# A change to a kernel

A Trainium2 kernel in raw Bass. Each change is traced through the code before it is run; then its result is given, and at the end why.

## The inputs

From the reference program:

~~~python
D_MODEL = 1024
BATCH = 1
SEQ = 1024
DEPTH = 1
DEC_BATCH = 8
DEC_SEQ = 1
PAST_LEN = 1024
PAGE_SIZE = 128
HEAD_DIM = 64
A_HEADS = 8
A_KV_HEADS = 4
A_GROUP = A_HEADS // A_KV_HEADS
D_ATTN = A_HEADS * HEAD_DIM
IDX_HEADS = 8
IDX_DIM = 64
TOPK_MAX = 256
Q_BLOCK = 128
N_BUCKETS = 32
MAX_DISTANCE = 128
H_HEADS = 8
H_KEY = 64
H_VAL = 64
D_HKEY = H_HEADS * H_KEY
D_HGRN = H_HEADS * H_VAL
HG_CHUNK = 64
D_MIX = D_ATTN + D_HGRN
EPS = 1e-6
SPLIT_WIDTHS = (D_ATTN, A_KV_HEADS * HEAD_DIM, A_KV_HEADS * HEAD_DIM, D_ATTN,
                IDX_HEADS * IDX_DIM, IDX_HEADS, IDX_DIM,
                D_HKEY, D_HKEY, D_HGRN, D_HGRN)
D_IN = sum(SPLIT_WIDTHS)
kernel_name = 'hymba_dsa_hgrn2_step'
F32 = jnp.float32
_drawn_inputs = setup_inputs
def setup_inputs(seed: int = 0) -> dict:
    key = jax.random.key(seed)
    ks = jax.random.split(key, 16)
    n_pages = PAST_LEN // PAGE_SIZE
    n_pool = (DEC_BATCH * n_pages * 5) // 4
    nrm = jax.random.normal
    page_table = jax.random.permutation(ks[0], n_pool)[:DEC_BATCH * n_pages]
    page_table = page_table.reshape(DEC_BATCH, n_pages).astype(jnp.int32)
    return {
        'x_prompt': nrm(ks[1], (BATCH, SEQ, D_MODEL), F32),
        'x_sample': nrm(ks[2], (DEC_BATCH, DEC_SEQ, D_MODEL), F32),
        'cache_k': nrm(ks[3], (DEPTH, n_pool, PAGE_SIZE, A_KV_HEADS, HEAD_DIM), F32),
        'cache_v': nrm(ks[4], (DEPTH, n_pool, PAGE_SIZE, A_KV_HEADS, HEAD_DIM), F32),
        'cache_ik': nrm(ks[5], (DEPTH, n_pool, PAGE_SIZE, IDX_DIM), F32),
        'state_hgrn': 0.5 * nrm(ks[6], (DEPTH, DEC_BATCH, H_HEADS, H_KEY, H_VAL), F32),
        'page_table': page_table,
        'rel_bias': 0.5 * nrm(ks[7], (N_BUCKETS, A_HEADS), F32),
        'ln_g': 1.0 + 0.1 * nrm(ks[8], (DEPTH, D_MODEL), F32),
        'w_in': nrm(ks[9], (DEPTH, D_MODEL, D_IN), F32) * D_MODEL ** -0.5,
        'q_norm_g': 1.0 + 0.1 * nrm(ks[10], (DEPTH, HEAD_DIM), F32),
        'k_norm_g': 1.0 + 0.1 * nrm(ks[11], (DEPTH, HEAD_DIM), F32),
        'hgrn_lb': nrm(ks[12], (DEPTH + 1, D_HKEY), F32),
        'hgrn_norm_g': 1.0 + 0.1 * nrm(ks[13], (DEPTH, H_VAL), F32),
        'w_out': nrm(ks[14], (DEPTH, D_MIX, D_MODEL), F32) * D_MIX ** -0.5,
    }
def setup_inputs(seed=0):
    import zlib
    import numpy as np
    out = dict(_drawn_inputs(seed))
    spreads = {}
    factors = {'rel_bias': 3.125, 'q_norm_g': 8.0}
    for name, (base, spread) in spreads.items():
        noise = np.random.default_rng([zlib.crc32(name.encode()), seed]).standard_normal(out[name].shape)
        drawn = base * np.exp(spread * noise) if base else spread * noise
        out[name] = __import__('jax').numpy.asarray(drawn.astype(out[name].dtype))
    for name, factor in factors.items():
        out[name] = (out[name] * factor).astype(out[name].dtype)
    return out
~~~

## The kernel

This version passes the check below. Parts that the changes do not touch are left out, as marked.

~~~python
import numpy as np
import concourse.bass as bass
from concourse import mybir
from contextlib import ExitStack
F32 = mybir.dt.float32
F32R = mybir.dt.float32r
BF16 = mybir.dt.bfloat16
F16 = mybir.dt.float16
I32 = mybir.dt.int32
ACT = mybir.ActivationFunctionType
ALU = mybir.AluOpType
AX = mybir.AxisListType
P = 128
D = 1024
KC = D // P
# ... lines 16 to 37 left out
def rows(i):
    return P if i < NT else SB
CHUNKS = [(0, 384), (384, 384), (768, 264)]
# ... lines 41 to 85 left out
GROUPS = {6: [0], 7: [1], 8: [2], 9: [3], 10: [4], 11: [5], 12: [6], 13: [7, 8], 14: [9], 15: [10], 16: [11]}
ITEMS_AT = {n: [4 * g + x for g in gs for x in range(4)] for n, gs in GROUPS.items()}
# ... lines 88 to 115 left out
def hymba_step(nc, x_prompt, x_sample, w_main, w_ix, cache_kt, cache_v, cache_ikt, state, pages,
# ... lines 117 to 119 left out
    with ExitStack() as ctx:
        cur = [16512]
# ... lines 122 to 125 left out
        def sb(name, shape, dt=F32):
            off = cur[0]
            cur[0] += (size(shape, dt) + 31) // 32 * 32
            assert cur[0] <= 229344, (name, cur[0])
            return at(name, shape, dt, off)
        def over(start, *parts):
            out = []
            for name, shape, dt in parts:
                out.append(at(name, shape, dt, start))
                start += (size(shape, dt) + 31) // 32 * 32
            out.append(start)
            return out
# ... lines 138 to 142 left out
        IDN = sb("ident", [P])
# ... lines 144 to 149 left out
        STAT = sb("x_stats", [4, NT + 1])
        LG = sb("ln_gain", [KC])
# ... lines 152 to 177 left out
        E8B = sb("row_select_b", [BR], BF16)
        IWC = sb("index_weight_col", [1])
        WSEL = sb("index_weight_sel", [SB])
        HMT = sb("head_mask_tmp", [SB])
        MX = sb("row_max", [8])
        NB = sb("neg_max", [8])
        RS = sb("row_sum", [2, 8])
        RI = sb("row_sum_inv", [8])
        MN = sb("ho_sample_stats", [3])
        SMS = sb("softmax_sample", [4])
        SN = sb("new_key_scores", [AH])
        UT = sb("bias_by_distance", [UL])
        XR0 = cur[0]
        XH = sb("xT_high", [KC, TT], F32R)
        XL = sb("xT_low", [KC, TT], F32R)
        QS, KA, KB, _ = over(XR0, ("qT_stack", [AH, TT], F32R), ("kT_high", [KVH, TT], F32R),
                             ("kT_low", [KVH, TT], F32R))
        WR = sb("w_raw", [2, 4, UW])
        W0 = cur[0]
        QRS, KRS, _ = over(W0 - 4096, ("q_rows_sample", [512], F32), ("k_rows_sample", [KVH, 2, HD], F32))
        KP = [over(W0 - 8192 + 4096 * x, (f"page_keys_{x}", [2, 512], F32))[0] for x in range(4)]
        VP = [over(W0 + o, (f"page_values_{x}", [NPG, UW], F32))[0] for x, o in enumerate((8192, 24576, -8192, 0))]
        WH = sb("w_high", [2, KC, UW], F32R)
        WL = sb("w_low", [2, KC, UW], F32R)
        S0T, VBT, QHP, _e = over(W0 + 8192, ("state_in", [SB, NG, HD], F32), ("v_spread", [SB, NG, HD], F32),
                                 ("hq_padded", [SB * NG, BR], F32))
        OSM, _ = over(W0 + 16384, ("out_by_head", [SB, UW], F32))
        assert _e <= cur[0]
        S0 = cur[0]
        SC = sb("scores", [SCW])
        SCS = sb("scores_sample", [PAST + 32])
        R0_ = cur[0]
        RB = sb("relu", [2, T])
        XB, _e = over(S0, ("x_rows", [6, D], F32))
        assert _e <= cur[0]
        MSK, = over(S0, ("mask", [SCW], BF16))[:1]
        HOR, HGR, HOSM, _e = over(S0 + SCW * 2, ("ho_in", [2, 512], F32), ("hgate_in", [2, 512], F32),
                                  ("ho_sample", [HD], F32))
        assert _e <= S0 + SCW * 4
        QR, KR, _ = over(S0 + SCW * 2, ("q_rows", [2, 512], F32), ("k_rows", [2, KVH, 2, HD], F32))
        SQ, _ = over(S0 + SCW * 2, ("square", [512], F32))
        XRS, YST, _ = over(S0 + SCW * 4, ("x_res", [2, UW], F32), ("y_rows", [2, UW], F32))
        MSKS, PTP, _e = over(S0 + SCW * 4, ("mask_sample", [PAST + 16], BF16), ("prob_T", [NPG, BR], F32))
        assert _e <= R0_, (_e, R0_)
        FB, QB, _ = over(R0_, ("decay_log", [T], F32), ("hq", [T], F32))
        PSM, _ = over(cur[0], ("prob_sample", [PAST + 4], F32))
        JK0 = cur[0]
        JK = sb("flag", [PAST + 8], F16)
        CU = sb("flag_count", [PAST + 8], F16)
        IKT2, _ = over(R0_, ("index_keys_T2", [PAST], F32))
        JA, _ = over(JK0, ("square_junk", [D], BF16))
        AGR, _ = over(JK0, ("agate_in", [2, 512], F32))
        I0 = cur[0]
        IQS = sb("iqT_stack", [IH, T - 2 * P], F32R)
        IA = sb("ikT_high_low", [T], F32R)
        IB = sb("ikT_low_high", [T], F32R)
        XB2, _ = over(I0 + IH // 2 * (T - 2 * P) * 4, ("x_rows_2", [3, D], F32))
        def x_buf(i):
            return XB[:, i, :] if i < 6 else XB2[:, i - 6, :]
        HV, HK, QI, ATB, HO, _e = over(I0, ("hv", [NT + 1, 512], F32), ("hk", [T], F32), ("q_decayed", [T], F32),
                               ("intra", [2, 2, P], F32), ("ho_rows", [NT, P], F32))
        QD, _ = over(_e - NT * P * 4, ("q_decayed_ref", [T], F32))
        assert _e <= cur[0], (_e, cur[0])
        AO, PB, _e = over(I0, ("attn_out", [NT + 1, 512], F32), ("prob", [3, T], F32))
        QPD, JKS, CUS, _ = over(I0, ("q_padded", [2, SB, BR], F32), ("flag_sample", [PAST + 8], F16),
                                ("flag_count_sample", [PAST + 8], F16))
# ... lines 244 to 249 stand in the diff
        KT = sb("k_ref", [NT * SUB * 10])
        KTN = sb("k_rows_h", [2, P])
        INM = sb("intra_mask", [2, P])
        BM = sb("pair_mask", [P])
        ST_OFF = cur[0]
        ST = sb("hgrn_state", [NG, P])
        TMP = sb("state_add", [2, P])
        RM = sb("scan_keep", [T], BF16)
        IXT, IKN, _e = over(H0, ("ix_T", [TT], F32), ("ik_rows", [NT + 1, HD], F32))
        IKT, _e = over(_e, ("index_keys_T", [3, PAST], F32))
        assert _e <= H0 + 8192 + 10240 + 1024
        IQP, _ = over(ST_OFF + 2048, ("iq_padded", [4, BR], F32))
        RSM, _e = over(H0, ("relu_sample", [PAST + 1], F32))
        BRAW, = over(R0_, ("bias_raw", [AH, NEAR], F32))[:1]
        BL, = over(R0_, ("bias_low", [AH, NEAR], F32R))[:1]
        VT, BH, PTS, _e = over(H0, ("values_T", [NT, UW], F32), ("bias_high", [AH, NEAR], F32R),
                               ("pT", [2, NT, P], F32))
        assert _e <= cur[0], (_e, cur[0])
        PSA = ctx.enter_context(nc.psum_tensor("psum", [P, 8 * 512], F32))
        def ps(bank, n=512, r=P, r0=0, o=0):
            return PSA[r0:r, bank * 512 + o:bank * 512 + o + n]
        d_q = nc.dram_tensor("q_spill", [TT, 512], F32).ap()
        d_k = nc.dram_tensor("k_spill", [TT, UW], F32).ap()
        d_ho = nc.dram_tensor("ho_spill", [TT, 512], F32).ap()
        d_gh = nc.dram_tensor("hgate_spill", [TT, 512], F32).ap()
        d_ga = nc.dram_tensor("agate_spill", [TT, 512], F32).ap()
        d_hv = nc.dram_tensor("hv_spill", [SB, 512], F32)
        d_ut = nc.dram_tensor("bias_spill", [AH, UL], F32)
        d_ao = nc.dram_tensor("attn_sample_spill", [SB, 512], F32).ap()
        class Sems(dict):
            def __missing__(self, name):
                self[name] = sem(name)
                return self[name]
        s = Sems()
        block = ctx.enter_context(nc.Block())
        def bc(ap, n):
            return bass.AP(ap.tensor, ap.offset, list(ap.ap) + [[0, n]])
        def rep(ap, n):
            return bass.AP(ap.tensor, ap.offset, [ap.ap[0], [0, n]] + list(ap.ap[1:]))
        def f(ap):
            return ap.bitcast(F32)
        def x_rows(i):
            return x_prompt[0, i * P:(i + 1) * P, :] if i < NT else x_sample[:, 0, :]
        OH, REL, _ = over(ST_OFF, ("bucket_of_distance", [UL], F32), ("rel_bias", [AH], F32))
        def row0(i):
            return min(i, NT) * P
        ALLS = [sum(1 for g in range((NT + 1) * len(STG_UNITS)) if g % 4 == x) * 16 for x in range(4)]
        QOUT = [sum(1 for g in range((NT + 1) * (STG_UNITS.index(UNITS.index(("q", 1))) + 1)) if g % 4 == x) * 16
                for x in range(4)]
        NA = NT * AH
        SIDE = {-1: [("queries", 0)], 0: [("new_key", 0)], HGRN_AT: [("hgrn", 0)],
                SOFT_AT + 4: [("probs_T", 0)], SOFT_AT + 5: [("prob_new", 0)]}
        for n in range(2 * SB):
            SIDE.setdefault(KEYS_AT[n], []).append(("keys", n))
            if n % SB == SB - 1:
                SIDE[KEYS_AT[n]].append(("logits", n // SB))
        for r, m in enumerate(ROUNDS_AT):
            SIDE.setdefault(m, []).append(("round", EARLY + r))
        SIDE[ROUNDS_AT[-1]].append(("sample_mask", 0))
        for c, m in enumerate(MASK_AT):
            SIDE.setdefault(m, []).append(("mask", c))
        for b in range(SB):
            SIDE.setdefault(VALUES_AT[b], []).append(("values", b))
        for m, v in HIGH_AT.items():
            SIDE.setdefault(m, []).append(("weights", v))
        for x, m in enumerate(MIX_AT):
# ... lines 316 to 350 left out
        def load_rows(sp, i):
# ... lines 352 to 360 left out
            sp.dma_start(KR[:, sl, :, 0, :], d_k[row0(i):row0(i) + P, :].rearrange("t (h d) -> t h d", d=HD))\
                .then_inc(s[f"qk_rows_in{sl}"], 16)
            sp.dma_start(QR[:, sl, :], d_q[row0(i):row0(i) + P, :]).then_inc(s[f"qk_rows_in{sl}"], 16)
# ... lines 364 to 416 left out
        def sp_tail(sp):
# ... lines 418 to 431 left out
            def load_mix(x):
# ... lines 433 to 435 left out
                for dst, src in ((HOR, d_ho), (HGR, d_gh), (AGR, d_ga)):
                    sp.dma_start(dst[0:rows(i), x % 2, :], src[row0(i):row0(i) + rows(i), :])\
# ... lines 438 to 443 left out
            def load_res(y):
                ge(sp, s["y_ready"], y - 1)
                sp.dma_start(XRS[0:rows(ORDER[OUTS[y][1]]), y % 2, :], y_part(y, x_prompt, x_sample))\
                    .then_inc(s[f"residual_in{y % 2}"], 16)
            def store_y(y):
                sp.wait_ge(s["y_ready"], y + 1)
                sp.dma_start(y_part(y, y_prompt, y_sample), YST[0:rows(ORDER[OUTS[y][1]]), y % 2, :])\
# ... lines 451 to 525 left out
        def gp_tail(gp, link):
# ... lines 527 to 545 left out
            def gain(x):
                r = rows(ORDER[x])
# ... lines 548 to 550 left out
            def gated(x):
                i = ORDER[x]
                r = rows(i)
# ... lines 554 to 589 left out
        def mix_high(act, x):
            i = ORDER[x]
            for h in range(2):
                act.wait_ge(s["mix_transposed"], 2 * x + h + 1)
                src = ps(5 + h).rearrange("p (k t) -> p k t", t=P)[:, :, 0:rows(i)]
                act.activation(XH[:, 4 * h:4 * h + 4, row0(i):row0(i) + rows(i)], src, ACT.Copy)\
                    .then_inc(s["mix_high_ready"], 1)
        def act_tail(act, link, high_w):
# ... lines 598 to 627 left out
            for m in range(NA + 1):
# ... lines 629 to 644 left out
                for side in SIDE.get(m1, ()) if m1 >= 0 else ():
# ... lines 646 to 719 left out
        def dve_tail(dve, link):
            def mix_rows(x):
                i = ORDER[x]
                r, sl = rows(i), x % 2
# ... lines 724 to 729 left out
            def mix_low(x):
                i = ORDER[x]
                c = slice(row0(i), row0(i) + rows(i))
                for h in range(2):
                    dve.wait_ge(s["mix_high_ready"], 2 * x + h + 1)
                    src = ps(5 + h).rearrange("p (k t) -> p k t", t=P)[:, :, 0:rows(i)]
                    dve.tensor_tensor(XL[:, 4 * h:4 * h + 4, c], src, f(XH[:, 4 * h:4 * h + 4, c]), ALU.subtract)\
                        .then_inc(s["mix_low_ready"], 1)
            def add_residual(y):
                r = rows(ORDER[OUTS[y][1]])
# ... lines 740 to 744 left out
            def sample(kind, b):
# ... lines 746 to 785 left out
                elif kind == "probs_T":
                    dve.wait_ge(s["sample_probs_transposed"], 1)
                    dve.tensor_copy(PTP[:, :, :].rearrange("p g n -> p (g n)"), ps(6)).then_inc(s["sample_probs_T_ready"], 1)
                    dve.tensor_scalar(DG[0:BR, :], IDN[0:BR, 0:BR], PSM[0:BR, PAST:PAST + 1], None, ALU.mult)\
# ... lines 790 to 801 left out
            for m in range(NA + 3):
# ... lines 803 to 819 left out
                for side in SIDE.get(m1, ()) if m1 >= 0 else ():
# ... lines 821 to 835 left out
        def pe_build(pe, i):
# ... lines 837 to 840 left out
            for j in range(KVH):
                last = pe.transpose(ps(2, P, o=j * P), KR[:, i % 2, j, :, :].rearrange("p a d -> p (a d)"), IDN[:, :])
            last.then_inc(s["k_rows_transposed"], 1)
            ge(pe, s["q_built"], i)
            for j in range(4):
                last = pe.transpose(ps(3, P, o=j * P), QR[:, i % 2, j * P:(j + 1) * P], IDN[:, :])
            last.then_inc(s["q_rows_transposed"], 1)
        def pe_tail(pe):
# ... lines 849 to 877 left out
            def transposes(m):
# ... lines 879 to 884 left out
                for b in range(tile(m) + 1):
                    last = pe.transpose(ps(4, P, o=b * P), PB[:, m % 3, b * P:(b + 1) * P], IDN[:, :])
# ... lines 887 to 900 left out
            def mix(x):
                i = ORDER[x]
                r = rows(i)
# ... lines 904 to 907 left out
                for h in range(2):
                    ge(pe, s["mix_low_ready"], 2 * x + h - 1)
                    for k in range(4):
                        src = (HOR[0:r, x % 2, k * P:(k + 1) * P] if h else AO[0:r, i, k * P:(k + 1) * P])
                        last = pe.transpose(ps(5 + h, r, o=k * P), src, IDN[0:r, 0:r])
                    last.then_inc(s["mix_transposed"], 1)
            def out(y):
# ... lines 915 to 923 left out
                for k in range(KC):
                    for a, ww in ((XH, WH), (XL, WH), (XH, WL)):
                        last = pe.matmul(ps(OBANK[y], UW, rows(i)), a[:, k, row0(i):row0(i) + rows(i)], ww[:, sl, k, :],
                                         start=k == 0 and a is XH and ww is WH, stop=k == KC - 1 and ww is WL)
                last.then_inc(s["out_done"], 1)
            def sample(kind, b):
                if kind == "queries":
                    pe.wait_ge(s["sample_qk_normed"], 1)
                    pe.wait_ge(s["intra_copied"], NT * NG)
                    for j in range(4):
                        last = pe.transpose(ps(6, SB, o=8 * j), QRS[0:SB, j * P:(j + 1) * P], IDN[0:SB, 0:SB])
# ... lines 935 to 967 left out
                elif kind == "probs_T":
                    pe.wait_ge(s["sample_probs_ready"], 1)
                    for g in range(NPG):
                        last = pe.transpose(ps(6, BR, o=g * BR), PSM[0:BR, g * P:(g + 1) * P], IDN[0:BR, 0:BR])
# ... lines 972 to 1002 left out
            for m in range(NA):
# ... lines 1004 to 1008 left out
                for side in SIDE.get(m, ()):
# ... lines 1010 to 1017 left out
        def _(sp):
            def load_x(g):
                for i in range(3 * g, 3 * g + 3):
                    sp.dma_start(x_buf(i)[0:rows(i)], x_rows(i)).then_inc(s[f"x_in{i}"], 16)
            load_x(0)
            sp.dma_start(IDN[:, :], c_ident).then_inc(s["ident_in"], 16)
            load_weights(sp, 0)
            sp.dma_start(LG[:, :], bass.AP(ln_g.tensor, 0, [[1, P], [P, KC]]), allow_slow_non_contiguous=True).then_inc(s["gain_in"], 16)
# ... lines 1026 to 1047 left out
            for u in range(3, NU):
# ... lines 1049 to 1052 left out
                for q, (v, form, i, c) in enumerate(jobs(u)):
# ... lines 1054 to 1062 left out
                    if kind in STAGED:
                        ge(sp, s["job_copied"], n + 1)
                        dst = {"gh": d_gh, "ga": d_ga, "q": d_q, "k": d_k}.get(kind)
# ... lines 1066 to 1068 left out
                        else:
                            dst = dst[row0(i):row0(i) + rows(i), a * UW:(a + 1) * UW]
                        sp.dma_start(dst, STG[0:rows(i), staged % 4, :]).then_inc(s[f"rows_out{staged % 4}"], 16)
# ... lines 1072 to 1083 left out
        def _(gp):
# ... lines 1085 to 1155 left out
            for u in range(2, NU):
# ... lines 1157 to 1176 left out
                for n in range(JOB0[u], JOB0[u + 1]):
                    for event in EVENTS.get(n, ()):
# ... lines 1179 to 1181 left out
        def _(act):
# ... lines 1183 to 1187 left out
            def squares(i):
                r = rows(i)
                act.wait_ge(s[f"x_in{i}"], 16)
                ge(act, s["x_squares_ready"], i)
                act.activation(JA[0:r, :], x_buf(i)[0:r], ACT.Square,
                               accum_out=STAT[0:r, 0, i:i + 1]).then_inc(s["x_squares_ready"], 1)
            def high_x(c, ks):
                t0, cw = CHUNKS[c]
                for k in ks:
                    act.wait_ge(s["x_transposed"], KC * c + k + 1)
                    act.activation(XH[:, k, t0:t0 + cw], ps(4 + k % 4, cw), ACT.Copy, scale=LG[:, k:k + 1])\
# ... lines 1199 to 1262 left out
            def evac(unit, q):
# ... lines 1264 to 1268 left out
                r = rows(i) if form == "N" else P
                if kind == "iq":
                    t0, cw = CHUNKS[c]
                    lo, hi = max(2 * P - t0, 0), min(T - t0, cw)
                    j = 2 * a + i
                    dst = slice(t0 + lo - 2 * P, t0 + hi - 2 * P)
# ... lines 1275 to 1284 left out
                elif kind == "ix":
                    t0, cw = CHUNKS[c]
                    hi = min(T - t0, cw)
                    act.activation(IXT[0:XW, t0:t0 + cw], ps(bank, cw, XW), ACT.Copy)
                    act.activation(IA[0:HD, t0:t0 + hi], ps(bank, hi, HD), ACT.Copy)
                    last = act.activation(IB[HD:P, t0:t0 + hi], ps(bank, hi, HD), ACT.Copy)
                elif kind == "hg":
                    t0, cw = CHUNKS[c]
                    hi = min(T - t0, cw)
# ... lines 1294 to 1299 left out
                    last = act.activation(dst[:, t0:t0 + hi], ps(bank, hi), fn)
# ... lines 1301 to 1316 left out
            def index_rows():
# ... lines 1318 to 1320 left out
                for g, (lo, hi) in enumerate(((0, 5), (5, NT), (NT, NT + 1))):
                    act.wait_ge(s["index_rows_transposed"], min(g, 1) + 1)
                    r = rows(lo)
# ... lines 1324 to 1335 left out
            def constants():
# ... lines 1337 to 1339 left out
                act.activation(IDB[:, :], IDN[:, :], ACT.Copy)
                act.activation(E8B[0:8, :], E8[0:8, :], ACT.Copy)
                act.activation(TRI[:, :], TRF[:, :], ACT.Copy).then_inc(s["init_act"], 1)
                act.activation(LB[:, :], OML[:, :], ACT.Sigmoid).then_inc(s["init_act"], 1)
            act.wait_ge(s["init_dve"], 1)
            act.activation(RI[:, 0:1], CNT[:, 0:1], ACT.Square)
            for i in range(3):
                squares(i)
            high_w(0)
            for i in range(3, 6):
                squares(i)
            act.wait_ge(s["gain_in"], 16)
            high_x(0, range(KC))
            high_w(1)
            for i in range(6, NT + 1):
                squares(i)
            for u in (0, *range(2, NU)):
                if 1 < u < NU - 1:
                    high_w(u + 1)
                for q in range(len(jobs(u))):
                    n = JOB0[u] + q
                    evac(u, q)
                    if n < 4:
                        high_x(1 + n // 2, range(4 * (n % 2), 4 * (n % 2) + 4))
                    if n == 4:
                        high_w(2)
                    if n == KEYS_ROWS_AT:
                        index_rows()
                    if n == JOB0[2]:
                        constants()
                    for m in ITEMS_AT.get(n, ()):
                        index_relu(m)
                    if n == SAMPLE_SUM_AT:
                        act.wait_ge(s["early_outputs_stored"], 32)
                        act.wait_ge(s["sample_index_done"], 4)
                        act.activation(RSM[0:BR, :], ps(4, PAST + 1, BR), ACT.Relu).then_inc(s["sample_index_relu"], 1)
                    if u - 1 in HGU and q == 1:
                        prep_log(HGU.index(u - 1))
                    for event in EVENTS.get(n, ()):
                        chunk(*event)
                    if n == BIAS_AT:
                        act_bias(act)
                    if n in BUILD_AT:
                        if n == JOB0[NU] - 1:
                            act.activation(RI[:, 0:1], IDN[:, 0:1], ACT.Exp)
                        act_query_tile(act, BUILD_AT[n])
                if u - 1 in HGU:
                    prep_exp(HGU.index(u - 1))
            act_tail(act, link, high_w)
        @block.vector
        def _(dve):
            chain = [0]
            def link(ins):
                chain[0] += 1
                ins.then_inc(s["dve_chain"], 1)
                dve.wait_ge(s["dve_chain"], chain[0])
            dve.memset(STAT[:, 0, :], 1.0)
            dve.memset(SQK[:, 0, :, :], 1.0)
            dve.memset(CNT[:, :], 0.0)
            dve.memset(U[:, :], 0).then_inc(s["init_dve"], 1)
            dve.wait_ge(s["init_dve"], 1)
            def x_roots(g):
                c = slice(3 * g, 3 * g + 3)
                dve.wait_ge(s["x_squares_ready"], 3 * g + 3)
                x, y, tmp = STAT[:, 1, c], STAT[:, 3, c], STAT[:, 2, c]
                link(dve.tensor_scalar(x, STAT[:, 0, c], 1.0 / D, EPS, ALU.mult, ALU.add))
                link(dve.tensor_scalar(y.bitcast(I32), x.bitcast(I32), -0.5, 1597463007.0, ALU.mult, ALU.add))
                for n in range(3):
                    link(dve.tensor_tensor(tmp, y, y, ALU.mult))
# ... lines 1409 to 1418 stand in the diff
                    dve.wait_ge(s["x_high_ready"], KC * c + k + 1)
                    dve.scalar_tensor_tensor(XL[:, k, t0:t0 + cw], ps(4 + k % 4, cw), LG[:, k:k + 1],
                                             f(XH[:, k, t0:t0 + cw]), ALU.mult, ALU.subtract).then_inc(s["x_low_ready"], 1)
            def constants():
                dve.wait_ge(s["const_in"], CONSTS_IN)
                dve.tensor_copy(BITI[:, :], BITF[:, :])
                dve.tensor_tensor(OML[:, :], LBR[:, 0, :], LBR[:, 1, :], ALU.subtract).then_inc(s["init_dve"], 1)
                dve.wait_ge(s["init_act"], 2)
                dve.tensor_scalar(OML[:, :], LB[:, :], -1.0, 1.0, ALU.mult, ALU.add).then_inc(s["lb_terms_ready"], 1)
                dve.tensor_scalar(NOML[:, :], LB[:, :], 1.0, -1.0, ALU.mult, ALU.add).then_inc(s["lb_terms_ready"], 1)
            def low_index(n, u, i, c):
                t0, cw = CHUNKS[c]
                dve.wait_ge(s["job_copied"], n + 1)
                if u == UIX:
                    hi = min(T - t0, cw)
                    for stack in (IB[0:HD, t0:t0 + hi], IA[HD:P, t0:t0 + hi]):
                        last = dve.tensor_tensor(stack, ps(BANK[n], hi, HD), f(IA[0:HD, t0:t0 + hi]), ALU.subtract)
                else:
                    lo, hi = max(2 * P - t0, 0), min(T - t0, cw)
                    j = 2 * UNITS[u][1] + i
                    dst = slice(t0 + lo - 2 * P, t0 + hi - 2 * P)
                    dve.tensor_tensor(IQS[HD:P, 2 * j, dst], ps(BANK[n], hi - lo, HD, o=lo), f(IQS[0:HD, 2 * j, dst]),
                                      ALU.subtract)
                    last = dve.tensor_tensor(IQS[0:HD, 2 * j + 1, dst], ps(BANK[n], hi - lo, P, HD, lo),
                                             f(IQS[HD:P, 2 * j + 1, dst]), ALU.subtract)
                last.then_inc(s["index_low_ready"], 1)
            def add_scores(m):
                t, h = ITEMS[m]
                w = P * (t + 1)
                sc = SC[:, SC0[t]:SC0[t] + w]
                dve.wait_ge(s["index_relu_ready"], m + 1)
                if h == 0:
                    ins = dve.tensor_scalar(sc, RB[:, m % 2, 0:w], IW[:, t, h:h + 1], None, ALU.mult)
                else:
                    dve.wait_ge(s["index_scores_added"], m)
                    ins = dve.scalar_tensor_tensor(sc, RB[:, m % 2, 0:w], IW[:, t, h:h + 1], sc, ALU.mult, ALU.add)
                ins.then_inc(s["index_scores_added"], 1)
            def index_weights():
                dve.wait_ge(s["index_weights_spread"], 1)
                dve.wait_ge(s["const_in"], CONSTS_IN)
                link(dve.tensor_tensor(HMT[0:BR, :], ps(7, IH, BR), HM[0:BR, 0:8], ALU.mult))
                link(dve.reduce_sum(IWC[0:BR, :], HMT[0:BR, :], axis=AX.X))
                dve.tensor_scalar(WSEL[0:BR, :], HM[0:BR, 8:16], IWC[0:BR, 0:1], None, ALU.mult)\
                    .then_inc(s["index_weights_selected"], 1)
            def sample_scores():
                dve.wait_ge(s["sample_index_summed"], 1)
                dve.tensor_copy(SCS[0:SB, 0:PAST + 1], ps(4, PAST + 1, SB)).then_inc(s["sample_index_ready"], 1)
            def search():
                dve.wait_ge(s["index_scores_causal"], 6)
                count(lambda k: 0.0, ALU.is_ge, chain[0])
                chain[0] += 6
                link(dve.tensor_scalar(XM[:, 0:6], CNT[:, 0:6], float(TOPK), -1.0, ALU.is_lt, ALU.mult))
            tiles = [(t - 2, SC[:, SC0[t]:SC0[t] + P * (t + 1)], P * (t + 1)) for t in range(2, NT)]
            def count(threshold, op, done):
                for k, sc, w in tiles:
                    dve.tensor_scalar(JK[:, 0:w], sc, threshold(k), None, op, ALU.add,
                                      accum_out=CNT[:, k:k + 1]).then_inc(s["dve_chain"], 1)
                    dve.wait_ge(s["dve_chain"], done + k + 1)
            def rounds(a, b):
                start = chain[0]
                with dve.Fori(a, b) as it:
                    done = (it - a) * 9 + start
                    dve.scalar_tensor_tensor(CAND[:, 0:6], U[:, 0:6], BITI[:, bass.ds(it, 1)], XM[:, 0:6],
                                             ALU.bitwise_or, ALU.bitwise_xor).then_inc(s["dve_chain"], 1)
                    dve.wait_ge(s["dve_chain"], done + 1)
                    count(lambda k: CAND[:, k:k + 1].bitcast(F32), ALU.is_ge, done + 1)
                    dve.tensor_scalar(HIT[:, 0:6], CNT[:, 0:6], float(TOPK), BITF[:, bass.ds(it, 1)],
                                      ALU.is_ge, ALU.mult).then_inc(s["dve_chain"], 1)
                    dve.wait_ge(s["dve_chain"], done + 8)
                    dve.tensor_tensor(U[:, 0:6], U[:, 0:6], HIT[:, 0:6], ALU.bitwise_or).then_inc(s["dve_chain"], 1)
                    dve.wait_ge(s["dve_chain"], done + 9)
                chain[0] = start + 9 * (b - a)
            def scan(j):
                dve.wait_ge(s["decay_logs_ready"], j + 1)
                dve.tensor_tensor_scan(FB[:, :], RM[:, :], FB[:, :], 0.0, ALU.mult, ALU.add)\
                    .then_inc(s["decay_sums_ready"], 1)
            def masks():
                link(dve.tensor_tensor(CAND[:, 0:6], U[:, 0:6], XM[:, 0:6], ALU.bitwise_xor))
                count(lambda k: CAND[:, k:k + 1].bitcast(F32), ALU.is_gt, chain[0])
                chain[0] += 6
                link(dve.tensor_scalar(NEED[:, 0:6], CNT[:, 0:6], -1.0, float(TOPK), ALU.mult, ALU.add))
# ... lines 1500 to 1511 stand in the diff
                for q, (v, form, i, c) in enumerate(jobs(u)):
                    n = JOB0[u] + q
                    if n < LOWS:
                        low_index(n, v, i, c)
                    if n < 4:
                        low_x(1 + n // 2, range(4 * (n % 2), 4 * (n % 2) + 4))
                    if n == JOB0[2]:
                        constants()
                    for m in ITEMS_AT.get(n, ()):
                        if m == 0:
                            index_weights()
                        add_scores(m)
            search()
            rounds(0, 3)
            sample_scores()
            scan(0)
            rounds(3, 15)
            scan(1)
            rounds(15, 26)
            scan(2)
            rounds(26, ROUNDS)
            masks()
            scan(3)
            dve_builds(dve, link, chain)
            dve_tail(dve, link)
        @block.tensor
# ... lines 1538 to 1549 stand in the diff
                bank = 6 + n % 2
                v = HV[:, c, j * P:(j + 1) * P]
                if kind == "intra":
                    if c == 0:
                        pe.wait_ge(s["prep_done"], j + 1)
                        pe.wait_ge(s["q_by_head_ready"], j + 1)
                    ge(pe, s["intra_copied"], n - 1)
                    o = 0
                    for i in range(NSUB):
                        w = SUB * (i + 1)
                        pe.matmul(ps(bank, 2 * SUB, w, o=2 * SUB * i), KT[:, o + c * w:o + (c + 1) * w],
                                  QT[:, :, c * P + i * SUB:c * P + (i + 1) * SUB], start=True, stop=True)
                        o += NT * w
                    o -= NT * P
                    pe.transpose(ps(bank, P, o=256), KT[:, o + c * P:o + (c + 1) * P], IDN[:, :]).then_inc(s["intra_products_ready"], 1)
                elif kind == "keys":
                    pe.wait_ge(s["intra_copied"], n + 1)
                    ge(pe, s["state_part_decayed"], n)
                    pe.matmul(ps(5, P), KTN[:, n % 2, :], v, start=True, stop=True).then_inc(s["state_part_ready"], 1)
                else:
                    ge(pe, s["state_updated"], n)
                    ge(pe, s["chunk_output_copied"], n)
                    if n == 0:
                        pe.wait_ge(s["init_gp"], 4)
                    pe.matmul(ps(4, P), QI[:, c * P:(c + 1) * P], ST[:, j, :], start=True, stop=False)
                    pe.wait_ge(s["intra_masked"], n + 1)
                    for hh in range(2):
                        last = pe.matmul(ps(4, HD, o=hh * HD), ATB[:, n % 2, hh, :], v[:, hh * HD:(hh + 1) * HD],
                                         start=False, stop=hh == 1)
                    last.then_inc(s["chunk_output_ready"], 1)
            def index_item(m):
                t, h = ITEMS[m]
                pe.wait_ge(s["index_low_ready"], lows_for(t, h))
                if m == 0:
                    pe.wait_ge(s["index_rows_copied"], 3)
                    pe.wait_ge(s["bias_table_copied"], 1)
                    pe.matmul(ps(7, IH, BR), E8[0:8, :], IW[0:8, NT, :], start=True, stop=True).then_inc(s["index_weights_spread"], 1)
                if t == 4:
                    pe.wait_ge(s["index_weights_selected"], 1)
                ge(pe, s["index_relu_ready"], m - 1)
                for c0 in range(0, P * (t + 1), 512):
                    w = min(512, P * (t + 1) - c0)
                    for kk, stack in enumerate((IA, IB)):
                        last = pe.matmul(ps(4 + 2 * (m % 2) + c0 // 512, w), IQS[:, h, (t - 2) * P:(t - 1) * P],
                                         stack[:, c0:c0 + w], start=kk == 0, stop=kk == 1)
                last.then_inc(s["index_products_ready"], 1)
            def index_rows():
                pe.wait_ge(s["job_copied"], IX_JOBS)
                pe.wait_ge(s["x_low_ready"], KC * 3)
                for g, (lo, hi) in enumerate(((0, 5), (5, NT + 1))):
                    for i in range(lo, hi):
                        last = pe.transpose(ps(6 + g, XW, rows(i), o=(i - lo) * XW), IXT[0:XW, row0(i):row0(i) + rows(i)],
                                            IDN[0:XW, 0:XW])
                    last.then_inc(s["index_rows_transposed"], 1)
                pe.wait_ge(s["const_in"], CONSTS_IN)
                pe.matmul(ps(4, UL, AH), REL[0:32, :], OH[0:32, :], start=True, stop=True).then_inc(s["bias_table_ready"], 1)
            def sample_index():
                pe.wait_ge(s["index_relu_ready"], len(ITEMS))
                pe.wait_ge(s["const_in"], CONSTS_IN)
                pe.wait_ge(s["init_act"], 1)
                pe.wait_ge(s["new_index_keys_ready"], 1)
                for bp in range(4):
                    pe.wait_ge(s[f"index_pages_in{bp}"], 16 * NPG)
                    for c in range(2):
                        keys = IKT2[:, c * 512:(c + 1) * 512] if bp == 3 else IKT[:, bp, c * 512:(c + 1) * 512]
                        pe.matmul(ps(4 + c, 512, BR), IQP[:, bp, :], keys, start=bp == 0, stop=bp == 3)
                    pe.matmul(ps(6, 1, BR), IQP[:, bp, :], IKNEW[:, bp:bp + 1], start=bp == 0, stop=bp == 3)\
                        .then_inc(s["sample_index_done"], 1)
            def sample_index_sum():
                pe.wait_ge(s["sample_index_relu"], 1)
                pe.wait_ge(s["index_weights_selected"], 1)
                for c, w in ((0, 512), (1, 512), (2, 1)):
                    last = pe.matmul(ps(4 + c, w, SB), WSEL[0:BR, :], RSM[0:BR, c * 512:c * 512 + w], start=True, stop=True)
                last.then_inc(s["sample_index_summed"], 1)
            def unit(group):
                begun = set()
                for q, (u, form, i, c) in enumerate(jobs(group)):
                    w, sl = width(u), u % 2
                    n = JOB0[group] + q
                    m = PREV[n]
                    if u not in begun:
                        begun.add(u)
                        pe.wait_ge(s["weights_low_ready"], 2 * u + 2)
                    if m >= 0:
                        pe.wait_ge(s["job_copied"], m + 1)
                        if m < LOWS:
# ... lines 1636 to 1644 stand in the diff
                                t0, cw = CHUNKS[c]
                                m_ = XW if u == UIX else P
                                last = pe.matmul(ps(BANK[n], cw, m_), ww[:, sl, k, i * P:i * P + m_], x[:, k, t0:t0 + cw],
                                                 start=first, stop=final)
                            else:
                                last = pe.matmul(ps(BANK[n], w, rows(i)), x[:, k, row0(i):row0(i) + rows(i)],
                                                 ww[:, sl, k, 0:w], start=first, stop=final)
                    last.then_inc(s["job_done"], 1)
                    if n < 4:
# ... lines 1654 to 1661 stand in the diff
                        sample_index_sum()
                    for event in EVENTS.get(n, ()):
# ... lines 1664 to 1670 stand in the diff
            pe_tail(pe)
_OUTS = [(1, T, D), (SB, 1, D), (1, 1, T, KVH, HD), (1, 1, T, KVH, HD), (1, 1, T, HD), (1, 1, HH, HD, HD),
         (1, SB, 1, KVH, HD), (1, SB, 1, KVH, HD), (1, SB, 1, HD), (1, SB, HH, HD, HD)]
def _columns():
    q, k, v, ga, iq, ix, hq, hf, hi, gh = 0, 512, 768, 1024, 1536, 2048, 2120, 2632, 3144, 3656
    part = {"iq": iq, "hv": hi, "q": q, "k": k, "v": v, "gh": gh, "ga": ga}
    out = []
    for kind, a in UNITS:
        if kind == "ix":
            out.append([(ix + IH, HD), (ix, IH)])
        elif kind == "hg":
            out.append([(hf + a * P, P), (hq + a * P, P)])
        else:
            out.append([(part[kind] + a * UW, UW)])
    return out
def _bucket(n):
    n = max(n, 0)
    if n < 16:
        return n
    large = 16 + int(np.float32(np.log(np.float32(n) / np.float32(16)) / np.float32(np.log(128 / 16))) * np.float32(16))
    return min(large, 31)
def _constants():
    oh = np.zeros((32, UL), np.float32)
    for m in range(UL):
        oh[_bucket(255 - m), m] += 1
        oh[31, m] -= 1
    bits = np.tile((2.0 ** np.arange(ROUNDS - 1, -1, -1)).astype(np.float32), (P, 1))
    e8 = np.zeros((2, 8, BR), np.float32)
    for b in range(SB):
        for h in range(AH):
            e8[0, b, b * AH + h] = 1
            e8[1, h, b * AH + h] = 1
    masks = np.zeros((P, 674), np.float32)
    sidx = np.arange(P)[:, None]
    masks[:, 0:256] = np.tile(sidx <= np.arange(P)[None], (1, 2))
    masks[:, 256:384] = (sidx // HD == np.arange(P)[None] // HD)
    for b in range(SB):
        for h in range(AH):
            masks[b * AH + h, 656 + h] = 1
            masks[b * AH + h, 664 + b] = 1
            masks[b * AH + h, 672 + h // 2 % 2] = 1
    masks[:, 400:528] = np.where(np.arange(P)[None] <= sidx, 0.0, NEG)
    masks[:, 528:656] = np.eye(P)[::-1]
    return {"c_ident": np.eye(P, dtype=np.float32), "c_oh": oh, "c_bits": bits, "c_e8": e8, "c_masks": masks}
def kernel(**inputs):
    import concourse.bacc as _bacc
    from concourse.bass_utils import run_bass_kernel_spmd as _run
    x = {k: np.asarray(v) for k, v in inputs.items()}
    w_in, w_out = x["w_in"][0], x["w_out"][0]
    def unit_layout(w):
        return w.reshape(2, 4, P, -1).transpose(0, 2, 1, 3)
    cols = _columns()
    parts = [np.concatenate([w_in[:, c:c + n] for c, n in cs], axis=1) for cs in cols]
    main = [unit_layout(w) for u, w in enumerate(parts) if u != UIX]
    main += [unit_layout(w_out[:, c * UW:(c + 1) * UW]) for c in range(NUO)]
    data = {
        "x_prompt": x["x_prompt"], "x_sample": x["x_sample"],
        "w_main": np.stack(main), "w_ix": unit_layout(parts[UIX]),
        "cache_kt": x["cache_k"][0].reshape(-1, P, 2, P).transpose(0, 3, 2, 1),
        "cache_v": x["cache_v"][0].reshape(-1, P, UW),
        "cache_ikt": x["cache_ik"][0].transpose(0, 2, 1),
        "state": x["state_hgrn"][0].reshape(SB, NG, 2, HD, HD).transpose(2, 3, 0, 1, 4),
        "pages": x["page_table"].reshape(1, -1),
        "rel": x["rel_bias"],
        "ln_g": np.broadcast_to(x["ln_g"][0], (P, D)),
        "q_g": np.broadcast_to(x["q_norm_g"][0], (P, HD)), "k_g": np.broadcast_to(x["k_norm_g"][0], (P, HD)),
# ... lines 1737 to 1742 left out
    for name, a in data.items():
# ... lines 1744 to 1751 left out
~~~

## The check

Each version is built for the chip and then run in the instruction-level simulator with its race detector on. The run must end, and the outputs must be finite and agree with the reference within bounds. A version can fail by a data race, a semaphore race, a deadlock, NaN or inf, wrong values, a read of memory that it has not written, or a refusal by the build. The simulator fills memory that was never written with NaN and refuses most reads of bytes that still belong to an earlier tile.

## Change 1, to the kernel above

~~~diff
--- before.py
+++ after.py
@@ -244,6 +244,7 @@
         assert _e <= cur[0]
         TRF, ANT, _ = over(cur[0], ("causal_add_f", [P], F32), ("antidiagonal", [P], F32))
         VN, PN, DG, _e = over(cur[0], ("v_new", [UW], F32), ("prob_new", [BR], F32), ("diag", [BR], F32))
+        XD, = over(cur[0] + 1024, ("x_scale_diag", [2, 3, P], F32))[:1]
         STG = sb("stage", [4, UW])
         H0 = cur[0]
         QT = sb("q_ref", [2, T])
@@ -1409,10 +1410,12 @@
                     link(dve.scalar_tensor_tensor(tmp, tmp, -0.5, x, ALU.mult, ALU.mult))
                     link(dve.scalar_tensor_tensor(y, tmp, 1.5, y, ALU.add, ALU.mult))
             def x_scale(g):
+                if g == 2:
+                    dve.wait_ge(s["x_transposed"], KC)
                 for i in range(3 * g, 3 * g + 3):
                     r = rows(i)
-                    dve.tensor_scalar(x_buf(i)[0:r], x_buf(i)[0:r], STAT[0:r, 3, i:i + 1], None, ALU.mult)\
-                        .then_inc(s["x_normed"], 1)
+                    dve.tensor_scalar(XD[0:r, g % 2, i % 3, 0:r], IDN[0:r, 0:r], STAT[0:r, 3, i:i + 1], None, ALU.mult)\
+                        .then_inc(s["x_scale_ready"], 1)
             def low_x(c, ks):
                 t0, cw = CHUNKS[c]
                 for k in ks:
@@ -1500,12 +1503,13 @@
                 for k, sc, w in tiles:
                     dve_mask(dve, link, k, P, sc, w, JK, CU, MSK[:, SC0[k + 2]:SC0[k + 2] + w])
                     dve.wait_ge(s["masks_ready"], k + 1)
+            dve.wait_ge(s["ident_in"], 16)
             x_roots(0)
             x_scale(0)
             x_roots(1)
+            x_scale(1)
             dve.wait_ge(s["gain_in"], 16)
             low_x(0, range(KC))
-            x_scale(1)
             x_roots(2)
             x_scale(2)
             for u in (0, 2, 3):
@@ -1538,12 +1542,13 @@
         def _(pe):
             def transpose_x(c, ks):
                 t0, cw = CHUNKS[c]
-                pe.wait_ge(s["x_normed"], 3 * c + 3)
+                pe.wait_ge(s["x_scale_ready"], 3 * c + 3)
                 for k in ks:
                     ge(pe, s["x_low_ready"], KC * c + k - 3)
                     for i in range(3 * c, 3 * c + 3):
-                        last = pe.transpose(ps(4 + k % 4, rows(i), o=row0(i) - t0), x_buf(i)[0:rows(i), k * P:(k + 1) * P],
-                                            IDN[0:rows(i), 0:rows(i)])
+                        r = rows(i)
+                        last = pe.matmul(ps(4 + k % 4, r, o=row0(i) - t0), x_buf(i)[0:r, k * P:(k + 1) * P],
+                                         XD[0:r, c % 2, i % 3, 0:r], start=True, stop=True)
                     last.then_inc(s["x_transposed"], 1)
             def chunk(kind, j, c):
                 n = NT * j + c
@@ -1636,9 +1641,13 @@
                             pe.wait_ge(s["index_low_ready"], m + 1)
                     if group == 0 and n > 0:
                         pe.wait_ge(s["x_low_ready"], KC * (c + 1))
+                    items = ITEMS_AT.get(n - 1, ())
                     for k in range(KC):
                         if n == 0:
                             pe.wait_ge(s["x_low_ready"], k + 1)
+                        if k % 2 == 1:
+                            for item in items[(k - 1) * len(items) // KC:(k + 1) * len(items) // KC]:
+                                index_item(item)
                         for x, ww in ((XH, WH), (XL, WH), (XH, WL)):
                             first, final = k == 0 and x is XH and ww is WH, k == KC - 1 and ww is WL
                             if form == "T":
@@ -1654,8 +1663,6 @@
                         transpose_x(1 + n // 2, range(4 * (n % 2), 4 * (n % 2) + 4))
                     if n == KEYS_ROWS_AT:
                         index_rows()
-                    for x in ITEMS_AT.get(n, ()):
-                        index_item(x)
                     if n == SAMPLE_AT:
                         sample_index()
                     if n == SAMPLE_SUM_AT:
@@ -1664,7 +1671,6 @@
                         chunk(*event)
                     if n in BUILD_AT:
                         pe_build(pe, BUILD_AT[n])
-            pe.wait_ge(s["ident_in"], 16)
             transpose_x(0, range(KC))
             for u in range(NU):
                 unit(u)
~~~

### Trace

1. The diff, in order.
 - Layout: `XD`, shape [2, 3, P] F32, is placed at `cur[0] + 1024`, just before `STG` is allocated at `cur[0]`.
 - `x_scale`: it no longer scales `x_buf` in place. It writes diagonals from `IDN` and `STAT` into `XD`, increments `x_scale_ready`, and for g = 2 waits for `x_transposed`.
 - DVE head: a wait on `ident_in` is added, and `x_scale(1)` moves ahead of `low_x(0)`.
 - `transpose_x`: `pe.transpose` becomes a matmul of `x_buf` with `XD` into banks 4 to 7, waiting on `x_scale_ready`.
 - `unit`: the items of job n-1 are issued inside job n, at odd k. The old loop after job n goes.
 - PE head: the wait on `ident_in` goes.

2. Bytes of `XD`. The key spill takes `KVH*HD` = 256 columns as `UW`, so `STG` is 4·256·4 = 4096 bytes. `XD` is 2·3·128·4 = 3072 bytes, at +1024 to +4096, which is exactly stage slots 1 to 3. `TRF` and `ANT` are 512 bytes each and end at +1024, so the constant loads miss it. `VN` also ends at +1024. `PN` and `DG` do overlap, but they hold probabilities of the attention tail. No allocation grows.

3. Can a staged row overwrite `XD` before its last read? The last read is `transpose_x(2, ...)`, issued after jobs 2 and 3. The shown evacuation path is on ACT, which runs `high_x(2, 4..7)` after `evac` of n = 3; those wait `x_transposed` up to 8·2+7+1 = 24. The increment is on the third matmul of each k, so 24 covers every `XD` read. Group 0 holds the index units 0 and 1, whose destinations include `IQS`, `IA`, `IB` and `IXT`. The staged evacuations come later in ACT order. Closed by that wait.

4. First contents of `XD`. For i = 0 to 7, `XD[0:128, g % 2, i % 3, 0:128]` is written whole, including the zeros of the identity. For i = 8, r = 8 and the 8×8 corner is written; the matmul reads the same 8×8 corner. `IDN` is read by DVE only after `dve.wait_ge(s["ident_in"], 16)`. `STAT[:, 3, c]` comes from `x_roots`, whose last linked instruction DVE has waited for. No unwritten byte is read.

5. Slot reuse. g = 0 uses slot 0, g = 1 slot 1, g = 2 slot 0 again. The g = 2 writes follow `dve.wait_ge(s["x_transposed"], KC)`, meaning 8 increments, all k of chunk 0. The Trainium skill states that matmuls complete in program order and that an increment on the instruction fires at completion. Thus the old diagonal is no longer read.

6. Does that wait close a cycle? DVE reaches it after `low_x(0, 0..7)`, which already needs `x_high_ready` 8, and ACT gives that only after `x_transposed` 8. The wait is met on arrival. Moving `x_scale(1)` earlier makes DVE need `x_squares_ready` 6 before `low_x(0)`; `x_roots(1)` needed it there before. ACT issues squares 3 to 5 before `high_x(0)`. PE needs `x_scale_ready` 3, 6 and 9 for the chunks, with `x_low_ready` k-3 for bank reuse; for chunk 0, k = 4 that is 1, from `low_x` k = 0. No cycle.

7. Who orders PE's read of raw `x_buf`? The chain is DMA to ACT (`x_in`), ACT to DVE (`x_squares_ready` 3g+3), DVE to PE (`x_scale_ready` 3c+3). PE's later uses of `IDN` follow DVE's `ident_in` wait through `x_scale_ready`, so the removed PE wait leaves no open read. For reuse, `IQS` heads 4 to 7 lie over `XB2` (offset 4·768·4 = 12288). The first index unit's heads 0 to 3 stay below it, and the next index unit's evacuation follows ACT's wait for 24. `SC` is written after relu, hence later still.

8. Operands and values of the matmul. Both operands are F32 in SBUF with K = r. The output is [128, r] in one bank at columns 0, 128, 256. Result element (d, t) is x[t, d]·scale[t], the transposed scaled row. Each of the three matmuls has `start=True`; the Trainium skill says this clears bits and not data, and nothing accumulates here, so the other columns survive. x is finite, so zero products add no NaN. Each result element is one product plus zeros.

9. Are all items issued? For four items, k = 1, 3, 5, 7 give slices 0:1, 1:2, 2:3, 3:4. For job 13's eight they give 0:2, 2:4, 4:6, 6:8. Job 7 issues items 0 to 3, job 14 issues 28 to 35, job 17 issues 44 to 47. The loop variable `item` leaves `m`, `x` and `last` of `unit` alone, and `job_done` still hangs on the job's final matmul.

10. Can an item break the open accumulation of job n? Items write banks 4 to 7. `BANK` is left out. Job reuse is guarded only by `PREV`, which names jobs; an index bank as job destination would already have run unguarded against `index_relu` reads. Item m also waits relu m-1, so the bank pair of item m-2 is drained.

11. Does the delay deadlock? ACT after `evac(n)` waits for items now in job n+1. That job's entry needs `job_copied` PREV+1 with PREV at most n, already given by `evac(n)`, and `index_low_ready` PREV+1, which DVE gives before its `add_scores` of n. Weights of the next unit come from `high_w(2)` at n = 4, or `high_w(u+1)` at the start of unit u, both ahead of the stalled relu. Item 2 in job 7 needs relu 1, which ACT issues after `evac(6)`, without job 7's completion. Item 0 needs `index_rows_copied` 3, done by ACT before relu 0.

12. Late consumers: `sample_index` waits relu 48, so it must sit at job 17 or later now. `SAMPLE_AT` is left out; nothing printed puts it at 16. The HGRN chunks depend on `scan(0)`, which follows all of `add_scores` on DVE.

13. Weighing: no fault follows from the printed lines. The riskiest access is `XD` inside the stage rows, closed by ACT's wait for `x_transposed` 24 and DVE's wait for 8. The remaining doubt is the unseen job numbers around the moved items. The forecast is a pass.

Verdict before the run: it passes the check (chance of passing: 83 in 100).

### Result

The version passed the check. It also gave the right result on a Trainium2 chip.

## Why change 1 passed

A near version failed with a data race:

~~~text
RaceCondition: Single-core race (core 0)
WRITE(causal_add_f_156) without proper synchronization with prior op READ(x_scale_diag_161) which is PE instruction #10, but this WRITE is only synchronized with PE instructions through #0. The current op is SDMA packets on HWDGE queue of SP (qSPDynamicHW) engines 0,1,2,3,4,5,6,7,8,9,10,11,12,13,14,15 (#30 on engine 0).
Prior Instruction I-6690 :  PE Matmult out=[dt.float32@psum_set+3584:[[4096, 128], [1, 128]]] in=[dt.float32@x_scale_diag_161_set:[[768, 128], [1, 128]], dt.float32@x_rows_121_set+384:[[6144, 128], [1, 128]]] start_tensor_calc=True stop_tensor_calc=True tile_size=(128, 128) tile_position=(0, 0) 
[cut]
~~~

From that version to this one:

~~~diff
--- before.py
+++ after.py
@@ -245,5 +245,5 @@
         TRF, ANT, _ = over(cur[0], ("causal_add_f", [P], F32), ("antidiagonal", [P], F32))
         VN, PN, DG, _e = over(cur[0], ("v_new", [UW], F32), ("prob_new", [BR], F32), ("diag", [BR], F32))
-        XD, = over(cur[0], ("x_scale_diag", [2, 3, P], F32))[:1]
+        XD, = over(cur[0] + 1024, ("x_scale_diag", [2, 3, P], F32))[:1]
         STG = sb("stage", [4, UW])
         H0 = cur[0]
~~~

The easiest place to break was the address of `XD`, which borrows bytes from other buffers. `TRF` and `ANT` are 512 bytes each from `cur[0]`, so they fill +0 to +1024. `XD` takes 2·3·128·4 = 3072 bytes from `cur[0] + 1024`, that is stage slots 1 to 3.

The near version put `XD` at `cur[0]`. Its message names the pair: a DMA write of `causal_add_f_156` on the SP queue against PE instruction #10 reading `x_scale_diag_161`. The read has `XD` offset 0, PSUM offset 3584 = bank 7 column 0, and `x_rows` offset 384 = 3·128. That is `transpose_x(0, ...)` at k = 3, i = 0, the tenth matmul. The write was ordered with PE only through #0. Moving the start by 1024 bytes removes the overlap.

`XD` still shares bytes with stage slots 1 to 3, and with `PN` and `DG`, which step 2 places in the attention tail. On ACT, `high_x` after job 3 waits `x_transposed` up to 24, past every read of `XD`. ACT's staged copies must follow it; the printed order supports this, though the unit list is left out. Within `XD`, `dve.wait_ge(s["x_transposed"], KC)` guards the reuse of slot 0.

The deciding rule, from the message, is that a DMA write that overlaps an earlier PE read needs an ordering after that read; the byte ranges come from the code.

The trace in hindsight. Step 2 decided it: it added up the bytes and found that the constant loads miss `XD`, the very overlap of the near version. Steps 3 and 5 closed the stage rows and the slot reuse. Step 3's "Group 0 holds the index units", step 10's inference about `BANK`, step 11's claim that the index rows are copied before relu 0 and step 12's placing of `SAMPLE_AT` rested on left-out lines. The simulator pass settles those doubts for the checker; the separate chip run gave a right result.

To carry over. When a change lays a new early buffer over space that other buffers share, add up the byte range of every buffer there, and for each overlap name the wait that orders its writers, constant-load DMAs included, after the last early read.
